# A change to a kernel

A Trainium2 kernel in raw Bass. Each change is traced through the code before it is run; then its result is given, and at the end why.

## The inputs

From the reference program:

~~~python
D_MODEL = 1024
BATCH = 1
SEQ = 1024
DEPTH = 1
MEM_LEN = 256
EPS = 1e-6
SB_HEADS = 16
SB_HEAD_DIM = 64
SB_WIDTH = SB_HEADS * SB_HEAD_DIM
SB_BLOCK = 128
SSD_EXPAND = 2
SSD_INNER = SSD_EXPAND * D_MODEL
SSD_HEAD_DIM = 64
SSD_HEADS = SSD_INNER // SSD_HEAD_DIM
SSD_GROUPS = 4
SSD_HEADS_PER_GROUP = SSD_HEADS // SSD_GROUPS
SSD_STATE = 128
SSD_CONV = 4
SSD_CHUNK = 128
SSD_CONV_DIM = SSD_INNER + 2 * SSD_GROUPS * SSD_STATE
MEM_HEADS = 4
MEM_HEAD_DIM = 256
MEM_WIDTH = MEM_HEADS * MEM_HEAD_DIM
N_BRANCHES = 3
D_FF = 4 * D_MODEL
IN_SIZES = (3 * SB_WIDTH, SSD_INNER, SSD_CONV_DIM, SSD_HEADS, MEM_WIDTH, N_BRANCHES * D_MODEL)
D_IN_PROJ = int(sum(IN_SIZES))
SPLIT_POINTS = tuple(int(v) for v in np.cumsum(IN_SIZES)[:-1])
kernel_name = "hybrid_gated_stickbreak_ssd_memxattn_block"
_drawn_inputs = setup_inputs
def setup_inputs(seed: int = 0) -> dict:
    key = jax.random.key(seed)
    ks = jax.random.split(key, 24)
    nrm = jax.random.normal
    f32 = jnp.float32
    def gain(k, n):
        return 1.0 + 0.05 * nrm(k, (DEPTH, n), f32)
    dt0 = jnp.exp(jax.random.uniform(ks[6], (DEPTH, SSD_HEADS), f32, minval=np.log(1e-3), maxval=np.log(1e-1)))
    dt_bias = dt0 + jnp.log(-jnp.expm1(-dt0))
    return {
        "x": nrm(ks[0], (BATCH, SEQ, D_MODEL), f32),
        "mem": nrm(ks[1], (BATCH, MEM_LEN, D_MODEL), f32),
        "norm_mix_pre": gain(ks[2], D_MODEL),
        "w_in": nrm(ks[3], (DEPTH, D_MODEL, D_IN_PROJ), f32) * D_MODEL ** -0.5,
        "conv_w": nrm(ks[4], (DEPTH, SSD_CONV, SSD_CONV_DIM), f32) * SSD_CONV ** -0.5,
        "conv_b": 0.02 * nrm(ks[5], (DEPTH, SSD_CONV_DIM), f32),
        "dt_bias": dt_bias,
        "a_log": jnp.log(jax.random.uniform(ks[7], (DEPTH, SSD_HEADS), f32, minval=1.0, maxval=16.0)),
        "d_skip": 1.0 + 0.1 * nrm(ks[8], (DEPTH, SSD_HEADS), f32),
        "ssd_norm": gain(ks[9], SSD_INNER),
        "norm_mem": gain(ks[10], D_MODEL),
        "w_mem_kv": nrm(ks[11], (DEPTH, D_MODEL, 2 * MEM_WIDTH), f32) * D_MODEL ** -0.5,
        "w_sb_out": nrm(ks[12], (DEPTH, SB_WIDTH, D_MODEL), f32) * SB_WIDTH ** -0.5,
        "w_ssd_out": nrm(ks[13], (DEPTH, SSD_INNER, D_MODEL), f32) * SSD_INNER ** -0.5,
        "w_mem_out": nrm(ks[14], (DEPTH, MEM_WIDTH, D_MODEL), f32) * MEM_WIDTH ** -0.5,
        "w_o": nrm(ks[15], (DEPTH, D_MODEL, D_MODEL), f32) * D_MODEL ** -0.5,
        "norm_mix_post": gain(ks[16], D_MODEL),
        "norm_mlp_pre": gain(ks[17], D_MODEL),
        "w_up": nrm(ks[18], (DEPTH, D_MODEL, D_FF), f32) * D_MODEL ** -0.5,
        "w_down": nrm(ks[19], (DEPTH, D_FF, D_MODEL), f32) * D_FF ** -0.5,
        "norm_mlp_post": gain(ks[20], D_MODEL),
    }
def setup_inputs(seed=0):
    import zlib
    import numpy as np
    out = dict(_drawn_inputs(seed))
    spreads = {}
    factors = {'conv_b': 16.615, 'norm_mem': 8.0, 'd_skip': 7.632, 'ssd_norm': 8.0}
    for name, (base, spread) in spreads.items():
        noise = np.random.default_rng([zlib.crc32(name.encode()), seed]).standard_normal(out[name].shape)
        drawn = base * np.exp(spread * noise) if base else spread * noise
        out[name] = __import__('jax').numpy.asarray(drawn.astype(out[name].dtype))
    for name, factor in factors.items():
        out[name] = (out[name] * factor).astype(out[name].dtype)
    return out
~~~

## The kernel

This version passes the check below. Parts that the changes do not touch are left out, as marked.

~~~python
from contextlib import ExitStack, contextmanager
from dataclasses import dataclass
from typing import Any
import concourse.bass as bass
from concourse import mybir
F32 = mybir.dt.float32
F32R = mybir.dt.float32r
ALU = mybir.AluOpType
ACT = mybir.ActivationFunctionType
AX_X = mybir.AxisListType.X
P = 128
D = 1024
KB = D // P
S = 1024
TB = S // P
HALF = 512
M = 256
MB = M // P
# ... lines 19 to 21 left out
GB = 4
MEM_HEADS = 4
MEM_SCALE = 256.0 ** -0.5
CONV = 4
# ... lines 26 to 69 left out
def norm_to_feature_major(nc, name, src, tokens, gain, xh, xl, consts):
    n_pairs = tokens // P // 2
    with stage(nc) as ctx:
        def sb(n, shape, dt=F32):
            return ctx.enter_context(nc.sbuf_tensor(f"{name}_{n}", shape, dt))
        def sem(n):
            return nc.alloc_semaphore(f"{name}_{n}")
# ... lines 77 to 91 left out
        def _(sp):
# ... lines 93 to 98 left out
        def _(act):
# ... lines 100 to 115 left out
        def _(dve):
# ... lines 117 to 140 left out
        def _(pe):
# ... lines 142 to 149 left out
class Ring:
    def __init__(self, nc, name, consts, raw, hi, lo):
        self.ones = consts["one"]
        self.raw, self.hi, self.lo = raw, hi, lo
        s = [nc.alloc_semaphore(f"{name}_{n}{i}") for n in ("loaded", "hi", "split", "used")
# ... lines 155 to 159 left out
def round_weights(nc, pool, ring, i, s):
    pool.wait_ge(ring.loaded[s], i * 16 + 16)
    pool.wait_ge(ring.used[s], i)
    nc.gpsimd.tensor_tensor(ring.hi[:, s].rearrange("p k n -> p (k n)"), ring.raw[:, s],
                            ring.ones[:].broadcast_to([P, D]), ALU.mult).then_inc(ring.hi_done[s], 1)
# ... lines 165 to 180 left out
def front(nc, ctx, a, proj, qk, kv, decay, table, dt_out, kept, xh, xl, consts):
    def sem(n):
        return nc.alloc_semaphore(f"fr_{n}")
    TILES, N_KV, Q = TB + MB, 2 * KB, KB // 2
    RAW, SLOTS, BACK = 4, 2, 5
    S1, S2, S3, A22, S4 = range(BACK)
    FIRST_COLS, LAST_COLS = slice(0, HALF), slice(HALF, S)
    LOWER, UPPER = slice(0, Q), slice(Q, KB)
    BLOCK_PAIRS = [(b, b + 1) for b in (*range(2, Z0 + Z_EARLY, 2), *range(MQ0, G0, 2))]
    PAIRS = len(BLOCK_PAIRS)
    N_SPLIT = sum(b < V0 for b, _ in BLOCK_PAIRS)
    FIRST_PAIR_ITEM = 2 + N_KV
    PRODUCTS = (1, 5, 2, 6, 7, 4, 3)
    T_ITEMS = (2, 5, 8, 11)
    def layout(stack, view, dt):
        def sb(n, shape, dt):
            return stack.enter_context(nc.sbuf_tensor(f"fr_{view}{n}", shape, dt))
        return {"t2": sb("t2", [P, 2, Q, HALF], dt), "t3": sb("t3", [P, 2, Q, HALF], dt), "t4": sb("t4", [P, 2, Q, HALF], dt),
                "w": sb("w", [P, RAW, D], F32), "fh": sb("fh", [P, SLOTS, D], F32R), "fl": sb("fl", [P, SLOTS, D], F32R),
                "back": sb("back", [P, 2 * BACK, HALF], dt), "sums": sb("sums", [P, 2, S], dt),
                "tiles": sb("tiles", [P, 4, S], dt), "hi": sb("hi", [P, 2, S], dt), "p1": sb("p1", [P, 2, HALF], F32)}
# ... lines 202 to 204 left out
    def small(n, shape, dt=F32):
        return ctx.enter_context(nc.sbuf_tensor(f"fr_{n}", shape, dt))
# ... lines 207 to 225 left out
    stats, gains, warm = small("stats", [P, 3, TILES]), small("gains", [P, 2, KB]), small("warm", [P, 1])
# ... lines 227 to 231 left out
    kv_tile = small("kvout", [P, 2, M])
    acc = ctx.enter_context(nc.psum_tensor("fr_ps", [P, 8, HALF], F32))
    def two_banks(b):
        return acc[:, b:b + 2].rearrange("p a n -> p (a n)")
    turned = [two_banks(4), two_banks(6)]
    ps_dtT = [acc[0:32, 3], acc[0:32, 6]]
# ... lines 238 to 244 stand in the diff
    squared, rooted, inverted, normed = sem("squared"), sem("rooted"), sem("inverted"), sem("normed")
    turned_done, gained, u_hi, u_split = sem("turned"), sem("gained"), sem("uhi"), sem("usplit")
    gains_loaded = sem("gains")
    w_loaded = [sem(f"wld{s}") for s in range(RAW)]
    first_rounded, first_w_split, first_used = sem("firstw"), sem("firstws"), sem("firstused")
    first_hi, first_lo, first_stored = sem("firsthi"), sem("firstlo"), sem("firstst")
    kv_hi, kv_split, kv_used, kv_out = (sem(n) for n in ("kvhi", "kvsplit", "kvused", "kvout"))
# ... lines 252 to 263 left out
        sem(n) for n in ("p1copied", "c11", "u2", "u3", "u4", "c22", "c21", "c12"))
# ... lines 265 to 296 left out
    def sync(sp, early_loads):
        def load_tile(i):
            if i >= 4:
                sp.wait_ge(normed, i - 3)
            src = a["x"][columns(i), :] if i < TB else a["mem"][columns(i - TB), :]
            sp.dma_start(x_tile[:, i % 4], src).then_inc(x_loaded[i % 4], 16)
        def load_item(n):
# ... lines 304 to 312 left out
            if n < 2:
                src = a["w_in"][n]
            elif n < FIRST_PAIR_ITEM:
                src = a["w_mem_kv"][n - 2]
            else:
                src = a["w_in"][BLOCK_PAIRS[(n - FIRST_PAIR_ITEM) // 2][n % 2]]
            sp.dma_start(raw_of(n), src).then_inc(w_loaded[n % RAW], 16)
        def store_kv(m):
            sp.wait_ge(kv_out, m + 1)
            sp.dma_start(kv[m], kv_tile[:, m % 2]).then_inc(kv_stored[m % 2], 16)
        def store_first():
            for b in range(2):
                sp.wait_ge(first_hi, b + 1)
                sp.dma_start(qk[0, b], hi_tiles[:, b].bitcast(F32)).then_inc(first_stored, 16)
                sp.wait_ge(first_lo, b + 1)
# ... lines 328 to 352 left out
        for dst, src in ((gains[:, 0], a["norm_mix_pre"]), (gains[:, 1], a["norm_mem"])):
# ... lines 354 to 361 left out
        for dst, src in ((wd, a["w_dt"]), (bias_row, a["dt_bias"].broadcast_to([P, 32])),
                         (a_row, a["a_log"].broadcast_to([P, 32]))):
# ... lines 364 to 389 left out
    def gpsimd(pool):
# ... lines 391 to 402 left out
        def weight_sums(c):
# ... lines 404 to 410 left out
            nc.gpsimd.tensor_tensor(sums[0], quarter_of(c, 1, 0), quarter_of(c, 1, 1), ALU.add).then_inc(summed_up, 1)
# ... lines 412 to 431 left out
        pool.wait_ge(u_split, TILES)
        nc.gpsimd.tensor_tensor(T2_raw, T3_raw, B11_raw, ALU.add).then_inc(t_far, 1)
# ... lines 434 to 437 left out
    def tensor(pe):
# ... lines 439 to 446 left out
        def piece(b, cols):
            half = cols.start // HALF
            out = acc[:, 2 * b + half, cols.start - half * HALF:cols.stop - half * HALF]
            for k in range(KB):
                for j, (l, r) in enumerate(split3((fh, xh), (fl, xl))):
                    last = nc.tensor.matmul(out, l[:, b, k * P:(k + 1) * P], r[:, k, cols],
                                            start=(k == 0 and j == 0), stop=(k == KB - 1 and j == 2))
            return last
        def pair_of(i):
# ... lines 456 to 466 stand in the diff
            for k in range(Q):
                for j, (l, r) in enumerate(split3(*zip(factor, moving))):
                    done = nc.tensor.matmul(bank(p, c), l[:, k * P:(k + 1) * P], r[:, k],
# ... lines 470 to 486 left out
                pe.wait_ge(t_split, 1)
            product(5, c, back_factor(S1), B12)
        def p2(c):
# ... lines 490 to 495 stand in the diff
            if c:
                pe.wait_ge(c11_made, c)
            else:
                pe.wait_ge(t_split, 2)
            product(6, c, back_factor(S2), T2)
        def p7(c):
            pe.wait_ge(back_split[S3], c + 1)
            if c:
# ... lines 504 to 510 stand in the diff
            if c:
                pe.wait_ge(u3_made, c)
            else:
# ... lines 514 to 522 left out
        def decays(h):
            for k in range(KB):
                for j, (l, r) in enumerate(split3((wdh, xh), (wdl, xl))):
# ... lines 526 to 530 left out
        for i in range(TB // 2):
            for n in range(2):
# ... lines 533 to 541 left out
                if 2 * i + n + 3 < TILES:
# ... lines 543 to 546 left out
        pe.wait_ge(gained, TILES)
        decays(1)
        pe.wait_ge(u_split, TILES)
        for m in range(N_KV):
            product_of_memory(m)
            if m == 3:
                pe.wait_ge(dtT_out, 2)
                pe.wait_ge(first_lo, 2)
# ... lines 555 to 577 left out
    def scalar(act):
# ... lines 579 to 592 left out
        def hi_of_first(b):
            act.wait_ge(first_used, b + 1)
            if b == 0:
                act.wait_ge(u_split, TILES)
                act.wait_ge(t_near, TB)
            nc.scalar.activation(hi_tiles[:, b], two_banks(2 * b), ACT.Copy).then_inc(first_hi, 1)
        def round_kv(m):
            n = m + 2
            act.wait_ge(w_loaded[n % RAW], loads_of(n))
            if m == 0:
                act.wait_ge(normed, TILES)
# ... lines 604 to 606 left out
                act.wait_ge(kv_used, m - 2)
            nc.scalar.activation(kv_slot(m)[0], raw_of(n), ACT.Copy).then_inc(kv_hi, 1)
        def evacuate_kv(m):
# ... lines 610 to 616 stand in the diff
                act.wait_ge(b12_stored, 32)
                act.wait_ge(dtT_done, 2)
            if n == 2:
# ... lines 620 to 625 left out
            out, src = {1: (B12[0], T1_raw), 2: (T2[0], T2_raw), 3: (T3[0], T3_raw), 4: (T4[0], T4_raw)}[n]
            nc.scalar.activation(out, src, ACT.Copy).then_inc(t_hi, 1)
# ... lines 628 to 636 left out
        def round_back(which, c):
# ... lines 638 to 644 left out
            elif which in (A22, S4):
                act.wait_ge(kv_used, N_KV)
# ... lines 647 to 716 left out
    def vector(dve):
        def invert(i):
            dve.wait_ge(rooted, i + 1)
            nc.vector.reciprocal(stats[:, 2, i:i + 1], stats[:, 1, i:i + 1]).then_inc(inverted, 1)
            dve.wait_ge(inverted, i + 1)
            if i >= 2:
                dve.wait_ge(turned_done, i - 1)
            nc.vector.tensor_scalar(u[:, i % 2], x_tile[:, i % 4], stats[:, 2, i:i + 1], None,
                                    ALU.mult).then_inc(normed, 1)
        def scale_turned(i):
            dve.wait_ge(turned_done, i + 1)
            if i >= 2:
                dve.wait_ge(u_split, i - 1)
                dve.wait_ge(u_hi, i - 1)
                dve.wait_ge(raw_kept, 2 * min(i - 1, TB // 2))
            if TB // 2 <= i - 2 < TB:
                dve.wait_ge(t_near, 2 * (i - 1 - TB // 2))
            which = 0 if i < TB else 1
            nc.vector.tensor_tensor(by_block(scaled[:, i % 2]), by_block(turned[i % 2]),
                                    gains[:, which][:, :, None].broadcast_to([P, KB, P]), ALU.mult).then_inc(gained, 1)
        def rest_of_u(i):
            dve.wait_ge(u_hi, i + 1)
            hi, lo = halves_of(i)
            nc.vector.tensor_tensor(lo, by_block(scaled[:, i % 2]), hi.bitcast(F32), ALU.subtract).then_inc(u_split, 1)
        def lo_of_first(b):
            dve.wait_ge(first_hi, b + 1)
            if b == 0:
                dve.wait_ge(turned_done, TILES)
            nc.vector.tensor_tensor(first_low[:, b], two_banks(2 * b), hi_tiles[:, b].bitcast(F32),
                                    ALU.subtract).then_inc(first_lo, 1)
# ... lines 747 to 755 left out
        def rest_of_t(n):
# ... lines 757 to 759 left out
            pair, src = {1: (B12, T1_raw), 2: (T2, T2_raw), 3: (T3, T3_raw), 4: (T4, T4_raw)}[n]
            nc.vector.tensor_tensor(pair[1], src, pair[0].bitcast(F32), ALU.subtract).then_inc(t_split, 1)
# ... lines 762 to 775 left out
        def c11(c):
# ... lines 777 to 779 left out
            if c == 0:
                dve.wait_ge(kv_used, N_KV)
            nc.vector.tensor_tensor(quarter_out(c, 0, FIRST_COLS), bank(2, c), p1_kept[:, c % 2], ALU.add).then_inc(c11_made, 1)
        def make_u2(c):
            dve.wait_ge(p_done[6], c + 1)
            nc.vector.tensor_tensor(quarter_out(c, 0, LAST_COLS), bank(6, c), p1_kept[:, c % 2], ALU.add).then_inc(u2_made, 1)
        def make_u3(c):
# ... lines 787 to 789 left out
            nc.vector.tensor_tensor(quarter_out(c, 1, FIRST_COLS), bank(7, c), quarter_out(c, 0, LAST_COLS),
                                    ALU.add).then_inc(u3_made, 1)
        def make_u4(c):
            dve.wait_ge(u3_made, c + 1)
            x = quarter_out(c, 0, LAST_COLS)
            nc.vector.tensor_tensor(x, bank(5, c), x, ALU.add).then_inc(u4_made, 1)
        def c22(c):
            nc.vector.tensor_tensor(quarter_out(c, 1, LAST_COLS), bank(5, c), quarter_out(c, 1, FIRST_COLS),
                                    ALU.add).then_inc(c22_made, 1)
# ... lines 799 to 803 left out
        def c12(c):
# ... lines 805 to 807 left out
            nc.vector.tensor_tensor(x, bank(3, c), x, ALU.add).then_inc(c12_made, 1)
        def lo_of_tile(c, row):
            dve.wait_ge(tile_hi, 2 * c + row + 1)
            x = 2 * (c % 2) + row
# ... lines 812 to 830 stand in the diff
        rest_of_kv(0)
        rest_of_kv(1)
        rest_of_kv(2)
# ... lines 834 to 836 left out
        for m in range(N_KV):
            if m + 3 < N_KV:
# ... lines 839 to 841 left out
            if m == 5:
                dve.wait_ge(small_loaded, 48)
                dve.wait_ge(dt_done, 1)
                nc.vector.tensor_tensor(dt_raw[:], ps_dt, bias_row[:, None, :].broadcast_to([P, TB, 32]),
                                        ALU.add).then_inc(dt_dve, 1)
                dve.wait_ge(dt_dve, 1)
                nc.vector.tensor_scalar(capped[:], dt_raw[:], 40.0, None, ALU.min).then_inc(dt_dve, 1)
            if m == 7:
                dve.wait_ge(dt_act, 3)
                nc.vector.tensor_tensor(dt_out[:], soft[:], dt_raw[:], ALU.max).then_inc(dt_dve, 1)
                nc.vector.tensor_scalar(a_row[:], a_row[:], -1.0, None, ALU.mult).then_inc(dt_dve, 1)
                dve.wait_ge(dt_dve, 4)
                nc.vector.tensor_tensor(da_out[:], dt_out[:], a_row[:, None, :].broadcast_to([P, TB, 32]),
                                        ALU.mult).then_inc(dt_dve, 1)
# ... lines 856 to 895 left out
    def load_kept(sp):
        sp.wait_ge(p_done[5], PAIRS)
        for part, x in enumerate(B12):
# ... lines 899 to 915 left out
def stick_breaking(nc, ctx, before, w_in, conv_w, conv_b, proj, qk, y, uh, ul, consts):
    def sb(n, shape, dt=F32):
        return ctx.enter_context(nc.sbuf_tensor(f"sb_{n}", shape, dt))
    def sem(n):
# ... lines 920 to 929 stand in the diff
    ident_r, hidden_r = sb("identr", [P, P], F32R), sb("hiddenr", [P, P], F32R)
    n_conv = MQ0 - X0
    cw, cb = sb("cw", [P, n_conv, CONV]), sb("cb", [P, n_conv])
    ps_z = ctx.enter_context(nc.psum_tensor("sb_psz", [P, S], F32))
# ... lines 934 to 937 left out
    scores, beta_done, keep_done, scanned, weighted = (
        sem(n) for n in ("scores", "beta", "keep", "scanned", "weighted"))
# ... lines 940 to 943 left out
    ps_g = ctx.enter_context(nc.psum_tensor("sb_psg", [P, 2, HALF], F32))
    small_loaded, zeroed = sem("small"), sem("zeroed")
    half_done = sem("halfdone")
    drained = [sem(f"drained{h}") for h in range(2)]
# ... lines 948 to 958 stand in the diff
    AT_STEP = (8, 10, 12, 14, 16, 18, 20, 22)
    fill_from = [0]
    for i in range(N):
        fill_from.append(fill_from[-1] + AT_STEP[i % TB])
    event_of = [i for i in range(N) for _ in range(AT_STEP[i % TB])]
    units, at_event, upto = [], [], []
    for i in range(EVENTS):
        here = []
        if i < N and i % STEPS in (V_AT, V_AT + 1):
            here += [("v", i // STEPS, 4 * (i % STEPS - V_AT), 4)]
        n = i - LAG
# ... lines 970 to 975 left out
    def kind_of(m):
        return kinds[m % PER]
    def begins(m):
        return event_of[m * 2 * PASSES]
    def ends(m, h):
        return event_of[m * 2 * PASSES + h * PASSES + PASSES - 1]
    def gates_before(m):
# ... lines 983 to 988 stand in the diff
    def row_of(m):
        return X0 + convs_before(m) if kind_of(m) == "x" else Z0 + Z_EARLY + gates_before(m)
    def load_q(sp, p, a):
        rows = slice(64 * a, 64 * a + 64)
        for half in range(2):
            to = slice(64 * half, 64 * half + 64)
            sp.dma_start(q_both[to, a].bitcast(F32), qk[half, p + Q0, rows]).then_inc(qk_loaded[a], 16)
    def load_k(sp, p, a):
        rows = slice(64 * a, 64 * a + 64)
        for half in range(2):
            to = slice(64 * half, 64 * half + 64)
            for part in range(2):
                sp.dma_start(k_twice[a][to, part].bitcast(F32), qk[part, p + K0, rows]).then_inc(qk_loaded[a], 16)
    def load_v(sp, p):
        signal, count = before.stored_at(V0 + p)
        sp.wait_ge(signal, count)
        sp.dma_start(v_raw[:], proj[V0 + p]).then_inc(v_loaded, 16)
    def load(sp, m):
# ... lines 1007 to 1009 left out
        sp.dma_start(ring.raw[:, s], w_in[row_of(m)]).then_inc(ring.loaded[s], 16)
    def early_loads(sp):
# ... lines 1012 to 1015 left out
        for dst, src in ((cw, conv_w), (cb, conv_b)):
            sp.dma_start(dst[:], src).then_inc(small_loaded, 16)
# ... lines 1018 to 1028 left out
    def sync(sp):
        def store(m):
            if kind_of(m) == "x":
                sp.wait_ge(silu_done, convs_before(m) + 1)
# ... lines 1033 to 1045 stand in the diff
                if at == V_AT + 2:
                    sp.wait_ge(turned, at_event[p * STEPS + V_AT + 1][0] + 1)
                    load_v(sp, p + 1)
                if at == TB:
# ... lines 1050 to 1053 left out
                sp.wait_ge(scores, p * STEPS)
                load_q(sp, p, 1)
                load_k(sp, p, 1)
            if at == Y_LAG + 1 and p >= 1:
# ... lines 1058 to 1065 stand in the diff
    def tensor(pe):
        def turn(u):
            kind, n, j0, cnt = units[u]
            if kind == "v" and u == at_event[n * STEPS + V_AT][0]:
# ... lines 1070 to 1074 left out
                pe.wait_ge(lo_done, u - 1)
            for j in range(j0, j0 + cnt):
                if kind == "v":
# ... lines 1078 to 1084 stand in the diff
            for x in range(first, min(end, FILL * 2 * PASSES)):
                m, h, k, j = x // (2 * PASSES), x // PASSES % 2, x % PASSES // 3, x % 3
                s = m % 2
# ... lines 1088 to 1098 left out
                last = nc.tensor.matmul(ps_g[:, h], l[:, s, k], r[:, k, h * HALF:(h + 1) * HALF],
# ... lines 1100 to 1102 left out
        def score(i):
# ... lines 1104 to 1113 left out
            first = S - cols
            for c in range(0, cols, HALF):
                e = min(cols, c + HALF)
                for part in range(2):
                    if c == 0 and part:
                        nc.tensor.matmul(ps_z[:, 0:P], ident_r[:], hidden_r[:], start=False, stop=False)
                    last = nc.tensor.matmul(ps_z[:, c:e], q_both[:, a, t * P:(t + 1) * P],
# ... lines 1121 to 1123 left out
        def weigh_values(n):
            G, a, t = n // 4, n // TB % 2, n % TB
            pe.wait_ge(lo_done, upto[n + LAG])
# ... lines 1127 to 1130 left out
            for j in range(t + 1):
                lo_col = max(0, j - (t - 3)) * P
                at = TB - 1 - j
                for part, w in enumerate((wth, wtl)):
                    last = nc.tensor.matmul(ps_y[:, lo_col:], v_both[:, a, at].rearrange("p h d -> p (h d)"),
# ... lines 1136 to 1138 left out
        for i in range(EVENTS):
# ... lines 1140 to 1145 left out
            if i >= Y_LAG and (i - Y_LAG) % 4 == 3:
                weigh_values(i - Y_LAG)
            if 0 < i < N:
                project(fill_from[i], middle)
            if LAG <= i < N + LAG:
                pe.wait_ge(weighted, i - LAG + 1)
# ... lines 1152 to 1155 left out
    def moved(u, dst, part):
        kind, n, j0, cnt = units[u]
        if kind == "v":
            ps = ps_t[:, u % 2, 0:cnt * P].rearrange("p (j a d) -> p a j d", j=cnt, a=2)
            return v_both[:, :, j0:j0 + cnt, part], ps
# ... lines 1161 to 1163 left out
    def scalar(act):
        def hi(u):
            kind, n, j0, _ = units[u]
            act.wait_ge(turned, u + 1)
            if kind == "v" and n and u == at_event[n * STEPS + V_AT][0]:
                act.wait_ge(y_done, n * 4)
            if kind == "w" and n >= 4 and n % 4 == 0 and j0 == TB - 1 - n % TB:
                act.wait_ge(y_done, n // 4)
            if kind == "w" and n == 0:
                for signal, count in before.outs:
                    act.wait_ge(signal, count)
            out, src = moved(u, wth, 0)
            nc.scalar.activation(out, src, ACT.Copy).then_inc(hi_done, 1)
        def evacuate(m, h):
            s, cols, kind = m % 2, slice(h * HALF, (h + 1) * HALF), kind_of(m)
            if h:
# ... lines 1180 to 1200 stand in the diff
                cols = (i % TB + 1) * P
                act.wait_ge(scores, i + 1)
                if i >= 3:
# ... lines 1204 to 1217 stand in the diff
                    if ends(m, h) == i:
                        evacuate(m, h)
            if i >= Y_LAG and (i - Y_LAG) % 4 == 3:
                G = (i - Y_LAG) // 4
# ... lines 1222 to 1226 left out
                nc.scalar.activation(y_tile[rows, (g % 2) * HALF:(g % 2 + 1) * HALF], ps_y[64:128],
                                     ACT.Copy).then_inc(y_upper, 1)
    def gpsimd(pool):
        def round_block(m):
# ... lines 1231 to 1237 left out
            nc.gpsimd.tensor_tensor(ring.hi[:, s].rearrange("p k n -> p (k n)"), ring.raw[:, s],
                                    ring.ones[:].broadcast_to([P, D]), ALU.mult).then_inc(ring.hi_done[s], 1)
# ... lines 1240 to 1248 left out
        for i in range(N):
            cols = (i % TB + 1) * P
            for m in range(1, FILL):
                if i == max(0, begins(m) - 2):
                    round_block(m)
                if i == max(0, begins(m) - 2) + 1:
# ... lines 1255 to 1261 stand in the diff
            dve.wait_ge(hi_done, u + 1)
# ... lines 1263 to 1290 stand in the diff
            rows = slice(64 * (g // 2), 64 * (g // 2) + 64)
            dve.wait_ge(y_done, G + 1)
            dve.wait_ge(y_upper, G + 1)
            half = y_tile[rows, (g % 2) * HALF:(g % 2 + 1) * HALF]
            nc.vector.tensor_tensor(half, ps_y[0:64], half, ALU.add).then_inc(y_out, 1)
# ... lines 1296 to 1300 left out
        nc.vector.memset(rest[:, :, 0:1], 1.0).then_inc(ones_set, 1)
        nc.vector.memset(padded[:, :, 0:CONV - 1], 0.0).then_inc(zeroed, 1)
        dve.wait_ge(ones_set, 1)
        dve.wait_ge(small_loaded, 32)
        for i in range(EVENTS):
            if i < N:
                cols = (i % TB + 1) * P
                dve.wait_ge(keep_done, i + 1)
                kept = rest[:, i % 3, 1:cols + 1]
                nc.vector.tensor_tensor_scan(kept, kept, kept, 1.0, ALU.mult, ALU.bypass).then_inc(scanned, 1)
            for u in at_event[i]:
# ... lines 1312 to 1322 stand in the diff
                        silu_of_gate(m, h)
            if i >= Y_LAG and (i - Y_LAG) % 4 == 3:
                add_halves((i - Y_LAG) // 4)
    return Programs(sync, gpsimd, tensor, scalar, vector), early_loads
def ssd(nc, w_in, w_out, proj, y, squares, decay, table, dt, d_rows, uh, ul, plain_ul, ps_first, consts):
    with stage(nc) as ctx:
        def sb(n, shape, dt_=F32):
            return ctx.enter_context(nc.sbuf_tensor(f"ssd_{n}", shape, dt_))
        def ps(n, shape):
            return ctx.enter_context(nc.psum_tensor(f"ssd_{n}", shape, F32))
        def sem(n):
            return nc.alloc_semaphore(f"ssd_{n}")
        R = HPG
        N = GROUPS * TB
        ring = Ring(nc, "sg", consts, sb("gw", [P, 2, D]), sb("gwh", [P, 2, KB, P], F32R), sb("gwl", [P, 2, KB, P], F32R))
        out_tile = sb("out", [P, 2, S])
# ... lines 1339 to 1350 left out
        part_sq, sum_sq, cb = sb("psq", [P, 2, P]), sb("ssq", [P, 2, P]), sb("cb", [P, P])
        tables, drow = sb("tables", [P, 3, TB, SSD_HEADS]), sb("drow", [P, GROUPS * GB])
        ps_g = ps_first[:, 0].rearrange("p (h n) -> p h n", h=2)
# ... lines 1354 to 1361 left out
        shifted, decayed, cb_done = (sem(n) for n in ("shifted", "decayed", "cb"))
# ... lines 1363 to 1371 left out
        g_stored = [sem(f"gstored{s}") for s in range(2)]
# ... lines 1373 to 1379 left out
        def ends(m, h):
            return (m * 2 * PASSES + h * PASSES + PASSES - 1) // SLOT
# ... lines 1382 to 1395 left out
        def _(sp):
            def load_bc(n):
                g, c = n // TB, n % TB
                for i, b in enumerate((B0, C0)):
                    sp.dma_start(bcT[:, n % 2, i], proj[b + g][:, c * P:(c + 1) * P]).then_inc(bc_loaded[n % 2], 16)
            def load_x(n):
                g, c = n // TB, n % TB
                src = proj[X0 + g * GB:X0 + (g + 1) * GB].rearrange("k p n -> p k n")[:, :, c * P:(c + 1) * P]
                sp.dma_start(xT[:, n % 2], src).then_inc(x_loaded[n % 2], 16)
            def load_z(n):
                g, c = n // TB, n % TB
                src = proj[Z0 + g * GB:Z0 + (g + 1) * GB].rearrange("k p n -> p k n")[:, :, c * P:(c + 1) * P]
                if n >= 2:
                    sp.wait_ge(y_done, n - 1)
                sp.dma_start(zT[:, n % 2], src).then_inc(z_loaded[n % 2], 16)
            def load_a(n):
                src = decay[0, n:n + 1].broadcast_to([P, R, P])
                sp.dma_start(a_row[:, n % 2], src).then_inc(a_loaded[n % 2], 16)
            def load_e(n):
                for half in range(2):
                    src = decay[1, n:n + 1].rearrange("a (q h) l -> a q h l", h=2)[:, :, half]
# ... lines 1417 to 1499 left out
        def _(pe):
# ... lines 1501 to 1594 left out
        def _(act):
# ... lines 1596 to 1690 left out
        def _(pool):
# ... lines 1692 to 1751 left out
        def _(dve):
# ... lines 1753 to 1833 left out
def merge_branches(nc, ctx, w_out, proj, kv, y, squares, ssd_gain, merged, yh, yl, plain_yl, ps, first_wh, first_wl, consts):
# ... lines 1835 to 1838 left out
    DB = 2
    UNITS, STEPS, PERIOD, MA0 = 2 * MEM_HEADS, 4, 5, 5
    STAT_AT = (7, 9, 20, 24)
    def sb(n, shape, dt=F32):
        return ctx.enter_context(nc.sbuf_tensor(f"mg_{n}", shape, dt))
    def sem(n):
        return nc.alloc_semaphore(f"mg_{n}")
    def ps_(n, shape):
        return ctx.enter_context(nc.psum_tensor(f"mg_{n}", shape, F32))
# ... lines 1848 to 1855 left out
    y_tile = sb("y", [P, HALF])
# ... lines 1857 to 1867 left out
    multiplied, summed = sem("mult"), sem("summed")
    gain_loaded, ssq_loaded, g_summed, g_rooted, g_inverted = (
        sem(n) for n in ("gain", "ssqld", "gsum", "groot", "ginv"))
    q_loaded, q_hi, q_split, k_loaded, k_hi, k_split = (
        sem(n) for n in ("qld", "qhi", "qsplit", "kld", "khi", "ksplit"))
    v_loaded, v_turned, v_hi, v_split = (sem(n) for n in ("vld", "vturned", "vhi", "vsplit"))
    scores, topped, lessened, e_done, inverted, prob_done = (
        sem(n) for n in ("scores", "topped", "less", "e", "inverted", "prob"))
# ... lines 1876 to 1900 left out
    def sync(sp, early):
# ... lines 1902 to 1923 left out
        def load_q(u):
            h, half = u // 2, u % 2
            if u:
                sp.wait_ge(q_split, u)
            src = proj[MQ0 + h * DB:MQ0 + (h + 1) * DB].rearrange("k p n -> p k n")[:, :, half * HALF:(half + 1) * HALF]
# ... lines 1929 to 1937 left out
        def store_memory(u, d):
            h, half = u // 2, u % 2
# ... lines 1940 to 1976 left out
    def gpsimd(pool):
# ... lines 1978 to 1987 left out
        def add(n):
# ... lines 1989 to 2282 left out
def mix_and_mlp(nc, ctx, merge, merged, w_o, x, mix_gain, mlp_gain, w_up, w_down, closing_gain, h, f_kept, dst, consts):
    def sem(n):
        return nc.alloc_semaphore(f"ff_{n}")
    T_SLOTS, RAW = 3, 3
    N_UP, PAIRS, Q = FF_CHUNKS * KB, FF_CHUNKS * KB // 2, KB // 2
# ... lines 2288 to 2299 left out
    def layout(stack, view, dt):
        def sb(n, shape, dt):
            return stack.enter_context(nc.sbuf_tensor(f"ff_{view}{n}", shape, dt))
# ... lines 2303 to 2306 left out
        sb("end", [P, 32], F32)
# ... lines 2308 to 2338 left out
    acc = ctx.enter_context(nc.psum_tensor("ff_ps", [P, 4, D], F32))
# ... lines 2340 to 2365 left out
        sem(n) for n in ("mixed", "msummed", "mrooted", "minverted", "mscaled", "hadded", "hst"))
# ... lines 2367 to 2370 left out
        sem(n) for n in ("t1made", "t1hi", "t1split", "t2made", "t2hi", "t2split"))
# ... lines 2372 to 2377 left out
        sem(n) for n in ("p1copied", "u2", "u3", "u4", "c22", "c21", "c12"))
# ... lines 2379 to 2382 left out
        sem(n) for n in ("dnhi", "dnsplit", "fhi", "fsplit", "blockused", "partdone"))
# ... lines 2384 to 2387 left out
        sem(n) for n in ("summed", "rooted", "inverted", "scaled", "finished", "lastadded", "stored"))
# ... lines 2389 to 2404 left out
    def chain(c):
        half = c // KB
# ... lines 2407 to 2510 left out
        for dst_, src in ((gain, mix_gain), (gains[:], mlp_gain)):
# ... lines 2512 to 3027 left out
    def vector(dve):
# ... lines 3029 to 3047 left out
        def scale_turned(t):
            dve.wait_ge(turned_done, t + 1)
            if t and t < TB - 1:
                dve.wait_ge(v_split, t)
            if 0 < t <= TB // 2:
                dve.wait_ge(b11_kept, t)
                dve.wait_ge(b21_kept, t)
            if TB // 2 < t < TB - 1:
                dve.wait_ge(t2_made, t - TB // 2)
                dve.wait_ge(t3_made, t - TB // 2)
            nc.vector.tensor_tensor(v_of(t), by_block(turned),
                                    gains[:, :, None].broadcast_to([P, KB, P]), ALU.mult).then_inc(gained, 1)
# ... lines 3060 to 3209 left out
        def invert(t):
            dve.wait_ge(rooted, t + 1)
            nc.vector.reciprocal(stats[:, 2, t:t + 1], stats[:, 1, t:t + 1]).then_inc(inverted, 1)
            dve.wait_ge(inverted, t + 1)
# ... lines 3214 to 3338 left out
def set_constants(nc, consts):
    with stage(nc) as ctx:
# ... lines 3341 to 3343 left out
        def _(pool):
# ... lines 3345 to 3354 left out
def layer(nc, a, out, scratch):
    proj, qk, y, kv, h = (scratch[n] for n in ("proj", "qk", "y", "kv", "h"))
    decay, table, squares = scratch["decay"], scratch["table"], scratch["squares"]
    with ExitStack() as ctx:
        def sb(c, n, shape, dt=F32):
            return c.enter_context(nc.sbuf_tensor(n, shape, dt))
# ... lines 3361 to 3368 left out
        with ExitStack() as c:
            xh, xl = sb(c, "uh", [P, KB, S], F32R), sb(c, "ul", [P, KB, S], F32R)
            with stage(nc) as begin:
# ... lines 3372 to 3377 left out
                def _(sp):
# ... lines 3379 to 3381 left out
                def _(pool):
# ... lines 3383 to 3385 left out
                def _(pe):
# ... lines 3387 to 3389 left out
                def _(act):
# ... lines 3391 to 3393 left out
                def _(dve):
                    first.vector(dve)
                    stick.vector(dve)
            ps_first = c.enter_context(nc.psum_tensor("first_ps", [P, 2, S], F32))
            first_weights = ssd(nc, a["w_in"], a["w_branch"], proj, y, squares, decay, table, dt, a["d_skip"], xh, xl,
                                plain_ul, ps_first, consts)
        with stage(nc) as rest:
            with ExitStack() as c:
# ... lines 3402 to 3404 left out
                c.enter_context(nc.psum_tensor("kept_ps", [P, 2, S], F32))
# ... lines 3406 to 3411 left out
            def _(sp):
# ... lines 3413 to 3415 left out
            def _(pool):
# ... lines 3417 to 3419 left out
            def _(pe):
# ... lines 3421 to 3423 left out
            def _(act):
# ... lines 3425 to 3427 left out
            def _(dve):
# ... lines 3429 to 3456 left out
def kernel(**inputs):
# ... lines 3458 to 3465 left out
    scratch = {n: nc.dram_tensor(f"scratch_{n}", shape, F32, kind=KIND).ap()
# ... lines 3467 to 3472 left out
~~~

## The check

Each version is built for the chip and then run in the instruction-level simulator with its race detector on. The run must end, and the outputs must be finite and agree with the reference within bounds. A version can fail by a data race, a semaphore race, a deadlock, NaN or inf, wrong values, a read of memory that it has not written, or a refusal by the build. The simulator fills memory that was never written with NaN and refuses most reads of bytes that still belong to an earlier tile.

## Change 1, to the kernel above

~~~diff
--- before.py
+++ after.py
@@ -238,7 +238,7 @@
     ps_dt = acc[:, 0, 0:TB * 32].rearrange("p (t c) -> p t c", t=TB)
     ps_cs = acc[:, 1].rearrange("p (a n) -> p a n", a=2)
     ps_csT = acc[0:32, 6:8].rearrange("p a n -> p (a n)")
-    ps_kv = [acc[:, b, 0:M] for b in (4, 5)]
+    ps_kv = [acc[:, b, 0:M] for b in (4, 5, 2)]
     def bank(p, c):
         return acc[:, (len(PRODUCTS) * c + PRODUCTS.index(p)) % 8]
     x_loaded = [sem(f"xld{s}") for s in range(4)]
@@ -456,11 +456,13 @@
             return slice(i * 2 * P, (i + 1) * 2 * P)
         def product_of_memory(m):
             pe.wait_ge(kv_split, m + 1)
-            if m >= 2:
-                pe.wait_ge(kv_out, m - 1)
+            if m >= len(ps_kv):
+                pe.wait_ge(kv_out, m - len(ps_kv) + 1)
+            if m == 2:
+                pe.wait_ge(first_lo, 2)
             for k in range(KB):
                 for j, (l, r) in enumerate(split3((kv_slot(m)[0], memh), (kv_slot(m)[1], meml))):
-                    last = nc.tensor.matmul(ps_kv[m % 2], l[:, k * P:(k + 1) * P], r[:, k],
+                    last = nc.tensor.matmul(ps_kv[m % len(ps_kv)], l[:, k * P:(k + 1) * P], r[:, k],
                                             start=(k == 0 and j == 0), stop=(k == KB - 1 and j == 2))
             last.then_inc(kv_used, 1)
         def product(p, c, factor, moving):
@@ -490,6 +492,8 @@
             if c:
                 pe.wait_ge(c22_made, c)
                 pe.wait_ge(u4_made, c)
+            else:
+                pe.wait_ge(kv_out, N_KV)
             product(2, c, front_factor(c, 1), B21)
         def p6(c):
             pe.wait_ge(back_split[S2], c + 1)
@@ -504,7 +508,6 @@
                 pe.wait_ge(u2_made, c)
             else:
                 pe.wait_ge(t_split, 3)
-                pe.wait_ge(kv_out, N_KV)
             product(7, c, back_factor(S3), T3)
         def p4(c):
             pe.wait_ge(back_split[A22], c + 1)
@@ -610,7 +613,7 @@
             act.wait_ge(kv_used, m + 1)
             if m >= 2:
                 act.wait_ge(kv_stored[m % 2], 16 * (m // 2))
-            nc.scalar.activation(kv_tile[:, m % 2], ps_kv[m % 2], ACT.Copy).then_inc(kv_out, 1)
+            nc.scalar.activation(kv_tile[:, m % 2], ps_kv[m % len(ps_kv)], ACT.Copy).then_inc(kv_out, 1)
         def round_t(n):
             if n == 1:
                 act.wait_ge(t_near, TB)
@@ -812,19 +815,20 @@
             nc.vector.tensor_tensor(tiles_low[:, x], tiles[:, x], hi_tiles[:, row].bitcast(F32),
                                     ALU.subtract).then_inc(tile_lo, 1)
         dve.wait_ge(gains_loaded, 32)
+        for i in range(3):
+            invert(i)
+            if i:
+                scale_turned(i - 1)
         for i in range(2):
-            invert(i)
-        scale_turned(0)
-        for i in range(1, TILES):
-            if i == 1:
-                rest_of_u(0)
-                scale_turned(1)
-                rest_of_u(1)
-                invert(2)
-            else:
-                scale_turned(i)
-                if i + 1 < TILES:
-                    invert(i + 1)
+            rest_of_u(i)
+        invert(3)
+        for i in range(2, TILES):
+            scale_turned(i)
+            if i == 2:
+                rest_of_u(i)
+            if i + 2 < TILES:
+                invert(i + 2)
+            if i > 2:
                 rest_of_u(i)
             if i == TB - 3:
                 take_decays(0)
@@ -920,10 +924,11 @@
         return nc.alloc_semaphore(f"sb_{n}")
     KV_BLOCKS = 2 * KB
     w_lo, wtl = sb("wl", [P, 2, KB, P], F32R), sb("wtl", [P, TB, HALF], F32R)
-    v_both, out_tile = sb("v", [P, 2, TB, 2, 64], F32R), sb("out", [P, 2, S])
+    v_both = sb("v", [P, 2, TB, 2, 64], F32R)
+    y_tile, _ = sb("y", [P, S]), sb("gap", [P, S])
     v_raw, sigm = sb("vraw", [P, S]), sb("sigm", [P, S])
     q_both, k_twice = sb("q", [P, 2, S], F32R), [sb(f"k{a}", [P, 2, S], F32R) for a in range(2)]
-    y_tile, beta, _ = sb("y", [P, S]), sb("beta", [P, 3, S]), sb("gap", [P, 3, S])
+    beta, out_tile = sb("beta", [P, 4, S]), sb("out", [P, 3, S])
     w_hi, wth, w_raw = sb("wh", [P, 2, KB, P], F32R), sb("wth", [P, TB, HALF], F32R), sb("w", [P, 2, D])
     ring = Ring(nc, "sb", consts, w_raw, w_hi, w_lo)
     rest, padded = sb("rest", [P, 3, S + 1]), sb("padded", [P, 2, CONV - 1 + S])
@@ -948,11 +953,11 @@
     z_sigm = [sem(f"zsigm{h}") for h in range(2)]
     multiplied = [sem(f"multiplied{h}") for h in range(2)]
     conv_step, sigm_done, silu_done = sem("convstep"), sem("sigm"), sem("silu")
-    g_stored = [sem(f"gstored{s}") for s in range(2)]
+    g_stored = [sem(f"gstored{s}") for s in range(3)]
     STEPS = 2 * TB
     N = SB_PAIRS * STEPS
-    LAG, Y_LAG = 2, 3
-    V_AT = 4
+    LAG, Y_LAG = 3, 4
+    V_AT = 5
     EVENTS = N + Y_LAG
     FILL = SB_PAIRS * PER
     PASSES = KB * 3
@@ -983,6 +988,10 @@
         return sum(kind_of(x) == "z" for x in range(m))
     def convs_before(m):
         return m - gates_before(m)
+    def tile_at(m):
+        return 2 if kind_of(m) == "z" else convs_before(m) % 2
+    def uses_before(m):
+        return gates_before(m) if kind_of(m) == "z" else convs_before(m) // 2
     def freed(h, m):
         by_dve = gates_before(m)
         return (drained[h], m - by_dve), (multiplied[h], by_dve)
@@ -1033,13 +1042,13 @@
             else:
                 sp.wait_ge(multiplied[0], gates_before(m) + 1)
                 sp.wait_ge(multiplied[1], gates_before(m) + 1)
-            sp.dma_start(proj[row_of(m)], out_tile[:, m % 2]).then_inc(g_stored[m % 2], 16)
+            sp.dma_start(proj[row_of(m)], out_tile[:, tile_at(m)]).then_inc(g_stored[tile_at(m)], 16)
         for i in range(EVENTS + 4):
             for m in range(2, FILL):
                 if i == max(0, begins(m) - 5):
                     load(sp, m)
             for m in range(FILL):
-                if i == ends(m, 1) + {"x": 5, "z": 2}[kind_of(m)]:
+                if i == ends(m, 1) + {"x": 6, "z": 2}[kind_of(m)]:
                     store(m)
             p, at = i // STEPS, i % STEPS
             if p + 1 < SB_PAIRS:
@@ -1058,8 +1067,9 @@
                 sp.wait_ge(y_out, p * 4)
                 sp.dma_start(y[Y_SB + p - 1], y_tile[:]).then_inc(stored, 16)
         sp.wait_ge(stored, 16 * SB_PAIRS)
+        for s, n in enumerate((convs_before(FILL) // 2, convs_before(FILL) // 2, gates_before(FILL))):
+            sp.wait_ge(g_stored[s], 16 * n)
         for s in range(2):
-            sp.wait_ge(g_stored[s], 16 * FILL // 2)
             sp.wait_ge(before.kv_stored[s], 16 * KV_BLOCKS // 2)
         for signal, count in before.outs:
             sp.wait_ge(signal, count)
@@ -1078,7 +1088,7 @@
                     src = v_raw[:, j * P:(j + 1) * P]
                 else:
                     c = j - (TB - 1 - n % TB)
-                    src = beta[:, n % 3, c * P:(c + 1) * P]
+                    src = beta[:, n % 4, c * P:(c + 1) * P]
                 last = nc.tensor.transpose(ps_t[:, u % 2, (j - j0) * P:(j - j0 + 1) * P], src, consts["ident"][:])
             last.then_inc(turned, 1)
         def project(first, end):
@@ -1180,21 +1190,21 @@
                 act.wait_ge(ring.used[s], m // 2 + 1)
             else:
                 act.wait_ge(half_done, m + 1)
-                if kind == "z" and m >= 2:
-                    act.wait_ge(g_stored[s], (m // 2) * 16)
+                if kind == "z" and uses_before(m):
+                    act.wait_ge(g_stored[2], uses_before(m) * 16)
                 if kind == "x" and convs_before(m) >= 2:
                     act.wait_ge(conv_step, (convs_before(m) - 1) * CONV)
             if kind == "x":
                 nc.scalar.activation(padded[:, convs_before(m) % 2, CONV - 1 + h * HALF:CONV - 1 + (h + 1) * HALF],
                                      ps_g[:, h], ACT.Copy).then_inc(drained[h], 1)
             else:
-                nc.scalar.activation(out_tile[:, s, cols], ps_g[:, h], ACT.Sigmoid).then_inc(z_sigm[h], 1)
+                nc.scalar.activation(out_tile[:, 2, cols], ps_g[:, h], ACT.Sigmoid).then_inc(z_sigm[h], 1)
         def sigmoid_of_conv(m):
             n = convs_before(m)
             act.wait_ge(conv_step, (n + 1) * CONV)
             if n:
                 act.wait_ge(silu_done, n)
-            nc.scalar.activation(sigm[:], out_tile[:, m % 2], ACT.Sigmoid).then_inc(sigm_done, 1)
+            nc.scalar.activation(sigm[:], out_tile[:, tile_at(m)], ACT.Sigmoid).then_inc(sigm_done, 1)
         act.wait_ge(zeroed, 1)
         for i in range(EVENTS):
             if i < N:
@@ -1204,14 +1214,14 @@
                     act.wait_ge(weighted, i - 2)
                 nc.scalar.activation(rest[:, i % 3, 1:cols + 1], ps_z[:, 0:cols], ACT.Sigmoid,
                                      scale=-0.125).then_inc(keep_done, 1)
-                if i >= 3:
+                if i >= 4:
                     act.wait_ge(turned, upto[i - 1])
-                nc.scalar.activation(beta[:, i % 3, 0:cols], ps_z[:, 0:cols], ACT.Sigmoid,
+                nc.scalar.activation(beta[:, i % 4, 0:cols], ps_z[:, 0:cols], ACT.Sigmoid,
                                      scale=0.125).then_inc(beta_done, 1)
             for u in at_event[i]:
                 hi(u)
             for m in range(FILL):
-                if kind_of(m) == "x" and i == ends(m, 1) + 3:
+                if kind_of(m) == "x" and i == min(ends(m, 1) + 4, EVENTS - 1):
                     sigmoid_of_conv(m)
             for m in range(FILL):
                 for h in range(2):
@@ -1255,7 +1265,7 @@
                     rest_of_block(m)
             pool.wait_ge(scanned, i + 1)
             pool.wait_ge(beta_done, i + 1)
-            nc.gpsimd.tensor_tensor(beta[:, i % 3, 0:cols], beta[:, i % 3, 0:cols], rest[:, i % 3, 0:cols],
+            nc.gpsimd.tensor_tensor(beta[:, i % 4, 0:cols], beta[:, i % 4, 0:cols], rest[:, i % 3, 0:cols],
                                     ALU.mult).then_inc(weighted, 1)
     def vector(dve):
         def lo(u):
@@ -1263,28 +1273,27 @@
             out, src = moved(u, wtl, 1)
             hi = moved(u, wth, 0)[0].bitcast(F32)
             nc.vector.tensor_tensor(out, src, hi, ALU.subtract).then_inc(lo_done, 1)
-        def convolve(m, taps):
-            n, s = convs_before(m), m % 2
-            for tap in taps:
-                if tap == 0:
-                    for h in range(2):
-                        dve.wait_ge(drained[h], n + 1)
-                    if m >= 2:
-                        dve.wait_ge(g_stored[s], (m // 2) * 16)
-                    nc.vector.tensor_scalar(out_tile[:, s], padded[:, n % 2, 0:S], cw[:, n, 0:1], cb[:, n:n + 1],
-                                            ALU.mult, ALU.add).then_inc(conv_step, 1)
-                else:
-                    dve.wait_ge(conv_step, n * CONV + tap)
-                    nc.vector.scalar_tensor_tensor(
-                        out_tile[:, s], padded[:, n % 2, tap:tap + S], cw[:, n, tap:tap + 1],
-                        out_tile[:, s], ALU.mult, ALU.add).then_inc(conv_step, 1)
+        def convolve(m, tap):
+            n, s = convs_before(m), tile_at(m)
+            if tap == 0:
+                for h in range(2):
+                    dve.wait_ge(drained[h], n + 1)
+                if uses_before(m):
+                    dve.wait_ge(g_stored[s], uses_before(m) * 16)
+                nc.vector.tensor_scalar(out_tile[:, s], padded[:, n % 2, 0:S], cw[:, n, 0:1], cb[:, n:n + 1],
+                                        ALU.mult, ALU.add).then_inc(conv_step, 1)
+            else:
+                dve.wait_ge(conv_step, n * CONV + tap)
+                nc.vector.scalar_tensor_tensor(
+                    out_tile[:, s], padded[:, n % 2, tap:tap + S], cw[:, n, tap:tap + 1],
+                    out_tile[:, s], ALU.mult, ALU.add).then_inc(conv_step, 1)
         def silu(m):
             dve.wait_ge(sigm_done, convs_before(m) + 1)
-            nc.vector.tensor_tensor(out_tile[:, m % 2], out_tile[:, m % 2], sigm[:], ALU.mult).then_inc(silu_done, 1)
+            nc.vector.tensor_tensor(out_tile[:, tile_at(m)], out_tile[:, tile_at(m)], sigm[:], ALU.mult).then_inc(silu_done, 1)
         def silu_of_gate(m, h):
             cols = slice(h * HALF, (h + 1) * HALF)
             dve.wait_ge(z_sigm[h], gates_before(m) + 1)
-            nc.vector.tensor_tensor(out_tile[:, m % 2, cols], ps_g[:, h], out_tile[:, m % 2, cols],
+            nc.vector.tensor_tensor(out_tile[:, 2, cols], ps_g[:, h], out_tile[:, 2, cols],
                                     ALU.mult).then_inc(multiplied[h], 1)
         def add_halves(G):
             g = G % 4
@@ -1312,11 +1321,10 @@
                 lo(u)
             for m in range(FILL):
                 end = ends(m, 1)
-                if kind_of(m) == "x" and i == end + 1:
-                    convolve(m, range(2))
-                if kind_of(m) == "x" and i == end + 2:
-                    convolve(m, range(2, CONV))
-                if kind_of(m) == "x" and i == end + 4:
+                for tap in range(0, CONV):
+                    if kind_of(m) == "x" and i == min(end + max(tap, 1), EVENTS - 1):
+                        convolve(m, tap)
+                if kind_of(m) == "x" and i == min(end + 5, EVENTS - 1):
                     silu(m)
                 for h in range(2):
                     if kind_of(m) == "z" and i == ends(m, h):
~~~

### Trace

1. The hunks in order.
- `ps_kv` goes from banks 4, 5 to banks 4, 5, 2 (`acc[:, b, 0:M]`).
- `product_of_memory` waits `kv_out` at lag 3, adds `first_lo >= 2` at m == 2, and indexes modulo 3.
- `p2(0)` gains `kv_out >= N_KV`; `p7(0)` loses it.
- `evacuate_kv` reads `ps_kv[m % 3]`.
- The vector prologue reorders `invert`, `scale_turned` and `rest_of_u`.
- Stick-breaking tiles: `out_tile` has 3 slots, `beta` 4, the gaps shrink. `g_stored` has 3 semaphores; LAG 2→3, Y_LAG 3→4, V_AT 4→5.
- `tile_at` and `uses_before` are new; store, final waits, sigmoid, convolve and silu follow them, with clamps to EVENTS - 1.

2. Banks of the memory products. `first_used` pieces use `2*b + half`, so banks 0 to 3. Bank 2 is half 0 of b = 1. Its readers are `hi_of_first(1)` and `lo_of_first(1)`, both through `two_banks(2)`. The `first_lo >= 2` wait at m == 2 covers the DVE read, and `lo_of_first` itself waits `first_hi >= b + 1`, so the ScalarE read is finished too. An existing wait at m == 3, `dtT_out >= 2` and `first_lo >= 2`, precedes unseen code. `ps_dtT[0]` is bank 3, `ps_dt` bank 0, `ps_cs` bank 1; none is bank 2. Bank 2 is closed at its first use.

3. `kv_out` arithmetic. At m = 3 the wait is `kv_out >= 1`, the evacuation of m = 0 from bank 4. At m = 15, `kv_out >= 13`, product 12, and 12 % 3 = 0 = 15 % 3. PE takes m in order and ACT evacuates in order, so the single counter is sound. `kv_slot` and `kv_split` are unchanged.

4. Next use of banks 4, 5, 2 by the pair products. `PRODUCTS = (1, 5, 2, 6, 7, 4, 3)`, so for c = 0: P1 bank 0, P5 bank 1, P2 bank 2, P6 bank 3, P7 bank 4, P4 bank 5, P3 bank 6. P2(0) is now first onto bank 2 and waits for all 16 evacuations. If PE issues in PRODUCTS order, P7(0) and P4(0) follow that wait, so bank 4 and 5 remain covered. Could the wait deadlock? `kv_out` needs ACT evacuations, which need `kv_used` (done before on PE) and `kv_stored`. ACT work ahead of the last evacuations would have to depend on P2 or later; formerly the wait at P7 sat two products later. ACT's `round_back` for A22 and S4 waits `kv_used >= N_KV`, already met. Whether ACT copies P1 or rounds S1 before the last evacuation needs only P1 or the weight sums, both ahead. P5 waits `t_split >= 1`, ahead as well. Nothing printed needs P2(0) before evacuation 15.

5. Vector prologue, run by hand. New order: inv0, inv1, scale0, inv2, scale1, rest0, rest1, inv3, scale2, inv4, rest2, (i=3) scale3, inv5, rest3, ..., scale8, rest... `invert(2)` waits `turned_done >= 1` for u slot 0; PE's transpose of tile 0 needs `normed >= 1`, given. It precedes scale1. `invert(3)` waits `turned_done >= 2`, met by PE after `normed >= 2`.
PE's transpose of tile i must wait for `turned[i % 2]` to be free: `gained >= i - 1`. Tile 2 needs scale0, done early; tile 3 needs scale1, done.
`scale_turned(2)` waits `u_split >= 1` and `u_hi >= 1` and `raw_kept >= 2`; rest0 has been issued. `invert(4)`: `turned_done >= 3`, tile 2. It needs normed 3, done. `invert(i+2)` at i needs `turned_done >= i + 1`, which `scale_turned(i)` already waited.

6. Does `scale_turned(i)` have rest of i-2 behind it? At i = 3, `u_split >= 2`: rest0 and rest1 issued. At i = 4, `u_split >= 3`: rest2 issued at i = 2. Fine throughout. `rest_of_u(i)` needs `u_hi >= i + 1`, from ACT after `gained`. ACT must also do square and sqrt for i+2 (`rooted`) before `invert(i+2)`. If ACT's order places the statistics of tile i+2 after `u_hi(i)` that is still ahead of nothing on DVE, because `gained(i)` precedes `invert(i+2)`. For the prologue, `invert(2)` needs `rooted >= 3` with only scale0 done and no rest; `invert(3)` needs `rooted >= 4` with scale1, rest1 done. ACT work before `rooted 3` could include hi(0), whose `gained 1` exists. If it includes hi(1), needing `gained >= 2`, scale1 comes after `invert(2)`: a cycle. Old order: scale0, rest0, scale1, rest1, invert(2). Thus the old DVE order let ACT run hi(0) and hi(1) before statistics 2. ACT's loop is left out, unchanged by the diff.

7. That question continues. In the old loop, `invert(i+1)` came after `scale_turned(i)` and before `rest_of_u(i)` for i >= 2, so ACT could have had root(i+1) after hi(i). For new `invert(i+2)` after scale(i), ACT may then have root(i+2) after hi(i) at most. If ACT ordered hi(i+1) before root(i+2), then at i: DVE waits root(i+2), ACT waits gained(i+1+1), which comes next on DVE: a deadlock. The ACT stats order is in omitted lines (579 to 592 and 647 to 716). `sync.load_tile(i)` waits `normed >= i - 3`, no obstacle. ACT running statistics well ahead is plausible, since `squared` and `rooted` need only loads; stats are per-column. Undecided by print.

8. Raw blocks and T sums. `raw_kept` and `t_near` waits at `scale_turned` come from the pool or ACT, keyed to gained. At i = 6, `t_near >= 2`; `t_near` needs halves of earlier tiles, already emitted. `rest_of_u` still precedes `take_decays` at the loop end.

9. Stick space. `v` unchanged; old out 2S, y S, beta 3S, gap 3S total 9S; new y S, gap S, beta 4S, out 3S total 9S. Equal in bytes.

10. `beta` slots. `weighted` writes slot i % 4; turn at event i + 3 reads it. ACT's write at i waits `turned >= upto[i - 1]`. `upto[i-1]` counts units through event i-1, whose score was (i-1) - 3 = i - 4, the prior occupant of slot i % 4. Closed. PE waits `weighted >= i - LAG + 1`; Pool's beta product of `rest[:, i % 3]` is guarded by `weighted >= i - 2`, unchanged. ACT at i waits turned through event i-1; PE turn at event i-1 follows score(i-1) or so: no cycle.

11. `V_AT = 5`: v units at steps 5 and 6, LAG 3. `v_raw` load at `V_AT + 2` uses the second event's unit. `v_both` at pair n is overwritten in `hi` after `y_done >= n*4`. Pair n-1's last `weigh_values` is at event 16n - 1 + 4 = 16n + 3; step 5 is 16n + 5, later. The old case was 16n + 2 against 16n + 4. ACT's `wth` guard at n % 4 == 0 waits `y_done >= n // 4`: unit of n at event n + 3, weigh n - 1 at n - 1 + 4 = n + 3. The same event on PE; with old LAG 2 and Y_LAG 3, also n + 2 and n + 2. `weigh_values(n)` waits `lo_done >= upto[n + LAG]`, at event n + 4. Consistent.

12. `out_tile` slots. x uses 0/1 by convolution count, z uses 2. `uses_before` for x is `c // 2`, and slot c % 2 has had c // 2 earlier stores: c = 3, one in slot 1. Stores on g_stored are one in flight per slot because the next writer waits all. The final counts `convs_before(FILL) // 2` for both slots are exact when the conv count is even: X0 to MQ0 blocks include 16 x, 4 B, 4 C, that is 24 conv blocks. An even number.

13. z slot 2 is single: sigmoid half h waits `g_stored[2] >= 16 * uses`; z store occurs at `ends + 2` on SP. Consecutive z blocks would need the store before; SP order could hold a z store behind an x store at ends + 6. That x store waits `silu_done`, at DVE event ends + 5. The z evacuation occurs on ACT at its ends, ahead of which x's sigmoid at ends + 4 is already issued if the event is later. For a z at event E needing the earlier z stored at E' + 2 with E' about one or more block spans earlier, SP events up to E' + 2 include x stores with ends <= E' - 4, whose silu lies at DVE event <= E' + 1. All before E when blocks span several events (48 passes against 8 to 22 per event is about 3 events). If two z blocks were adjacent, E - E' is about 3 >= 2: still satisfied.

14. Conv timing. Taps at end+1, +1, +2, +3, sigmoid at +4, silu +5, store +6; tap 0 and 1 at the same event in tap order. When clamped at EVENTS - 1, DVE does taps 0..3 then silu, waiting ACT's sigmoid at the same event, after `conv_step`. The ACT sigmoid in that event follows `hi(u)` and precedes the evacuate loop; DVE `lo(u)` precedes the convolution; no cycle unless the block's own `ends` equals EVENTS - 1. Evacuation of an x block waits `conv_step >= (c - 1)*CONV`, the block two conversions back, taps done at +3. With 1536-pass blocks at late t, 22 per event, a block takes about 48/22, under 3 events; two blocks take over 4 events, later than tap +3. `sigm` waits `silu_done >= n`: silu(n-1) is at end+5, sigmoid(n) at end'+4, with end' >= end + 2. DVE issues silu first or in order; no inversion.

15. The clamp of the last store: `i == ends + 6` within EVENTS + 4, EVENTS = N + 4, so up to N + 7 and ends <= N - 1 + ... gives at most N + 5. Reached. The last blocks' DVE work at EVENTS - 1 = N + 3 precedes.

16. Weighing: waits on both bank 2 and banks 4, 5 close, beta and out slots close, and the space is unchanged. The riskiest new access is the product into bank 2 at m = 2, closed by `pe.wait_ge(first_lo, 2)`, and the later `p2(0)` closed by `pe.wait_ge(kv_out, N_KV)`. The residual risk is a hang in the reordered prologue, dependent on an unprinted ACT order. The forecast is a pass.

Verdict before the run: it passes the check (chance of passing: 70 in 100).

### Result

The version passed the check. It also gave the right result on a Trainium2 chip.

## Why change 1 passed

A near version failed with a data race:

~~~text
PsumBankConflict: PSUM bank conflict (core 0): PE WRITE(fr_ps) and the earlier Activation READ(fr_ps) both use PSUM bank 4, partitions 0-31, and nothing orders them: the earlier instruction is Activation instruction #47 and engine PE is only synchronized with Activation instructions through #44.
Prior Instruction I-8099 : ACT Activation wait:S[fr_kvused]>=1 out=[dt.float32@fr_kvout_set:[[512, 128], [1, 256]]] in=[dt.float32@fr_ps_set+2048:[[4096, 128], [1, 256]], 0, 1, 0] func=ActivationFunctionType.Copy  update:S[fr_kvout]++1
[cut]
~~~

From that version to this one:

~~~diff
--- before.py
+++ after.py
@@ -239,5 +239,5 @@
     ps_cs = acc[:, 1].rearrange("p (a n) -> p a n", a=2)
     ps_csT = acc[0:32, 6:8].rearrange("p a n -> p (a n)")
-    ps_kv = [acc[:, b, half * M:(half + 1) * M] for half in range(2) for b in (4, 5)]
+    ps_kv = [acc[:, b, 0:M] for b in (4, 5, 2)]
     def bank(p, c):
         return acc[:, (len(PRODUCTS) * c + PRODUCTS.index(p)) % 8]
@@ -459,4 +459,6 @@
             if m >= len(ps_kv):
                 pe.wait_ge(kv_out, m - len(ps_kv) + 1)
+            if m == 2:
+                pe.wait_ge(first_lo, 2)
             for k in range(KB):
                 for j, (l, r) in enumerate(split3((kv_slot(m)[0], memh), (kv_slot(m)[1], meml))):
@@ -491,4 +493,6 @@
                 pe.wait_ge(c22_made, c)
                 pe.wait_ge(u4_made, c)
+            else:
+                pe.wait_ge(kv_out, N_KV)
             product(2, c, front_factor(c, 1), B21)
         def p6(c):
@@ -505,5 +509,4 @@
             else:
                 pe.wait_ge(t_split, 3)
-                pe.wait_ge(kv_out, N_KV)
             product(7, c, back_factor(S3), T3)
         def p4(c):
~~~

The easiest place to break is the added third accumulator of the memory products, because PE may now run three products ahead of ScalarE's evacuations. In `ps_kv = [acc[:, b, 0:M] for b in (4, 5, 2)]` each entry has a bank of its own. `pe.wait_ge(kv_out, m - len(ps_kv) + 1)` makes product m wait for evacuation m - 3, the last reader of that same bank. The first use of bank 2 is covered by `pe.wait_ge(first_lo, 2)`, and its next use by `pe.wait_ge(kv_out, N_KV)` in `p2`.

The near version packed four half-bank entries into banks 4 and 5. Entry 2 was the second half of bank 4, and product 2 waited for no evacuation. The message's `S[fr_kvused]>=1` and offset 2048 identify the reader as `evacuate_kv(0)` on bank 4; the writer is likely `product_of_memory(2)` in the bank's other columns.

The deciding rule is in the message and in the Trainium skill's PSUM page: engines collide by bank and partition quadrant, even at disjoint columns. The kernel before the change used one entry in each of banks 4 and 5, with `kv_out >= m - 1` from m = 2.

The trace in hindsight. The forecast was right. Step 3 decided it: at m = 15 the wait is `kv_out >= 13`, and products 12 and 15 share entry 0. Steps 2 and 4 closed bank 2 before and after.

Step 5 is false in "scale2, inv4, rest2": at i == 2 the code calls `rest_of_u(i)` before `invert(i + 2)`, so the order is scale2, rest2, inv4. Step 14 is false in "1536-pass blocks": a block has 2 * 24 = 48 passes.

Steps 6 to 8 rested on left-out ScalarE and Pool lines. The pass settles the feared prologue deadlock for the simulator, and the correct chip run shows no hang there either. Step 13 assumed the unprinted order of block kinds. It is also false in "sigmoid half h waits": the `g_stored[2]` wait stands in the `else` of `if h:`, so only half 0 waits, and ScalarE's program order covers half 1. For two adjacent z blocks, half 0 ends 24 passes after the earlier block, not a whole block of 48, so "about 3" events is too many for the half that waits.

To carry over. When accumulators are added to a PSUM rotation so that TensorE runs further ahead, check that the entries reachable before the evacuation wait lie in different banks, since disjoint columns of one bank still conflict, and that a borrowed bank's earlier readers and next writer are ordered.
